# A change to a kernel

A Trainium2 kernel in raw Bass. Each change is traced through the code before it is run; then its result is given, and at the end why.

## The inputs

From the reference program:

~~~python
D_MODEL = 1024
BATCH = 1
SEQ = 128
DEPTH = 4
DEC_BATCH = 1
DEC_SEQ = 256
PAST_LEN = 128
GRID_W = 64
N_MIXERS = 3
N_ATTN_LAYERS = (DEPTH + 2) // 3
N_CONV_LAYERS = (DEPTH + 1) // 3
N_HGRN_LAYERS = DEPTH // 3
N_MOD = 9
N_NORMS = 6
D_FF = 2816
FFN_RES = 0.5
ATTN_HEADS = 16
ATTN_KV_HEADS = 4
ATTN_GROUPS = ATTN_HEADS // ATTN_KV_HEADS
HEAD_DIM = 64
ATTN_DIM = ATTN_HEADS * HEAD_DIM
WINDOW = 128
BLOCK = 128
ATTN_SCALE = HEAD_DIM ** -0.5
ROPE_BASE = 10000.0
ROPE_PAIRS_PER_AXIS = HEAD_DIM // 4
CONV_WIDTH = 3
HGRN_HEADS = 8
HGRN_DK = 128
HGRN_DV = D_MODEL // HGRN_HEADS
HGRN_FD = HGRN_HEADS * HGRN_DK
CHUNK = 16
EPS = 1e-6
kernel_name = 'hybrid_diffusion_prefix_trunk_step'
_drawn_inputs = setup_inputs
def setup_inputs(seed: int = 0) -> dict:
    key = jax.random.key(seed)
    ks = jax.random.split(key, 24)
    nrm = lambda k, shape, s: jax.random.normal(k, shape, jnp.float32) * s
    D = D_MODEL
    qkv_dim = ATTN_DIM + 2 * ATTN_KV_HEADS * HEAD_DIM
    return {
        'x_prompt': nrm(ks[0], (BATCH, SEQ, D), 1.0),
        'x_sample': nrm(ks[1], (DEC_BATCH, DEC_SEQ, D), 1.0),
        'cache_k': nrm(ks[2], (DEC_BATCH, N_ATTN_LAYERS, PAST_LEN, ATTN_KV_HEADS, HEAD_DIM), 1.0),
        'cache_v': nrm(ks[3], (DEC_BATCH, N_ATTN_LAYERS, PAST_LEN, ATTN_KV_HEADS, HEAD_DIM), 1.0),
        'state_hgrn': nrm(ks[4], (DEC_BATCH, N_HGRN_LAYERS, 2, HGRN_HEADS, HGRN_DK, HGRN_DV), 0.5),
        'c': nrm(ks[5], (DEC_BATCH, D), 1.0),
        'c_ctx': nrm(ks[6], (D,), 1.0),
        'w_ada': nrm(ks[7], (DEPTH, D, N_MOD * D), 0.5 * D ** -0.5),
        'b_ada': nrm(ks[8], (DEPTH, N_MOD * D), 0.01),
        'norm_g': 1.0 + nrm(ks[9], (DEPTH, N_NORMS, D), 0.05),
        'w_ffn_in': nrm(ks[10], (DEPTH, 2, D, 2 * D_FF), D ** -0.5),
        'w_ffn_out': nrm(ks[11], (DEPTH, 2, D_FF, D), D_FF ** -0.5),
        'w_attn_qkv': nrm(ks[12], (N_ATTN_LAYERS, D, qkv_dim), D ** -0.5),
        'w_attn_o': nrm(ks[13], (N_ATTN_LAYERS, ATTN_DIM, D), ATTN_DIM ** -0.5),
        'attn_sink': nrm(ks[14], (N_ATTN_LAYERS, ATTN_HEADS), 1.0),
        'w_conv_in': nrm(ks[15], (N_CONV_LAYERS, D, 3 * D), D ** -0.5),
        'conv_w': nrm(ks[16], (N_CONV_LAYERS, CONV_WIDTH, D), CONV_WIDTH ** -0.5),
        'conv_b': nrm(ks[17], (N_CONV_LAYERS, D), 0.01),
        'w_conv_out': nrm(ks[18], (N_CONV_LAYERS, D, D), D ** -0.5),
        'w_hgrn_in': nrm(ks[19], (N_HGRN_LAYERS, D, 3 * HGRN_FD + 2 * D), D ** -0.5),
        'hgrn_lb': nrm(ks[20], (2, DEPTH, HGRN_FD), 1.0),
        'hgrn_norm_g': 1.0 + nrm(ks[21], (N_HGRN_LAYERS, HGRN_DV), 0.05),
        'w_hgrn_out': nrm(ks[22], (N_HGRN_LAYERS, D, D), D ** -0.5),
    }
def setup_inputs(seed=0):
    import zlib
    import numpy as np
    out = dict(_drawn_inputs(seed))
    spreads = {}
    factors = {'state_hgrn': 8.0, 'attn_sink': 8.0, 'conv_b': 22.205, 'hgrn_norm_g': 17.066}
    for name, (base, spread) in spreads.items():
        noise = np.random.default_rng([zlib.crc32(name.encode()), seed]).standard_normal(out[name].shape)
        drawn = base * np.exp(spread * noise) if base else spread * noise
        out[name] = jnp.asarray(drawn.astype(out[name].dtype))
    for name, factor in factors.items():
        out[name] = (out[name] * factor).astype(out[name].dtype)
    return out
~~~

## The kernel

This version passes the check below. Parts that the changes do not touch are left out, as marked.

~~~python
from contextlib import ExitStack
import numpy as np
import concourse.bass as bass
from concourse import mybir
F32 = mybir.dt.float32
F32R = mybir.dt.float32r
I32 = mybir.dt.int32
ALU = mybir.AluOpType
ACT = mybir.ActivationFunctionType
AX_X = mybir.AxisListType.X
P = 128
D = 1024
DC = D // P
TP, TS = 128, 256
T = TP + TS
# ... lines 16 to 20 left out
HEADS, KVH, HD = 16, 4, 64
# ... lines 22 to 26 left out
HT = 11
SLOT = HT * P
ADA_COLS = 2 * P
LEVELS = 7
CREDIT = 4
# ... lines 32 to 37 stand in the diff
CORE_AT = 6
def host_constants():
    ident = np.eye(P, dtype=np.float32)
    sel = np.zeros((P, 8), np.float32)
    for q in range(4):
# ... lines 43 to 60 left out
        for kt in range(2):
# ... lines 62 to 80 left out
def build(nc, ins, outs, n_sub=12):
# ... lines 82 to 88 left out
    def at_a(f):
        return 0 if f == 0 else 3 * f - 1 if f <= FC - 3 else 56 + 2 * (f - FC + 3)
# ... lines 91 to 128 left out
    for s in range(N_SUB):
        mine, srcs = ffn_blocks(s) if sub_kind[s] == "ffn" else mixer_blocks(s)
        first_block.append(len(blocks))
        at = len(blocks)
        for ph in mine:
            ph.block0, ph.use0 = at, list(uses)
            at += 4 * ph.groups
            if ph.kind != "qkv":
                uses = [u + (ph.groups if ph.kind != "hgrn" else
                             sum(hgrn_bank(p) == j for p in range(4 * ph.groups))) for j, u in enumerate(uses)]
        in_blocks.append(at - len(blocks))
        use_end.append(list(uses))
        phases.append(mine)
        blocks += srcs
    first_block.append(len(blocks))
    def n_blocks(s):
        return first_block[s + 1] - first_block[s]
    def ffn_number(s):
        return sub_kind[:s].count("ffn")
# ... lines 148 to 175 stand in the diff
    def mod_cols(u):
        return slice(u * DC, (u + 1) * DC)
    def norm_col(s, post):
        return (s // 3 * N_NORMS + (s % 3) * 2 + post) * DC
    at = [16544]
    end_of_sbuf = 229344
    def place(name, shape, dt, offset=None):
        size = int(np.prod(shape[1:])) * 4
        size = (size + 31) // 32 * 32
        if offset is None:
            offset = at[0]
            at[0] += size
            assert at[0] <= end_of_sbuf, (name, at[0])
        return nc.alloc_sbuf_tensor_at(name, shape, dt, offset=offset)
# ... lines 190 to 203 left out
    h_end = at[0]
    raw = place("raw", [P, RAW, D], F32)
    w_hi = place("w_hi", [P, RING, D], F32R)
    w_lo = place("w_lo", [P, RING, D], F32R)
    x_at = at[0]
    at[0] += 67584
    x_end = at[0]
    o_hi = place("o_hi", [P, DC, T], F32R, x_at)
    o_lo = place("o_lo", [P, DC, T], F32R, x_at + 4 * DC * T)
    h2_hi = place("h2_hi", [P, H2, T], F32R, x_at)
    h2_lo = place("h2_lo", [P, H2, T], F32R, x_at + 4 * H2 * T)
    span = (x_at + 2 * 4 * DC * T, x_end)
    put = pool_of(span)
    og = put("og", [P, 2, D])
# ... lines 218 to 223 stand in the diff
    ada_raw = place("ada_raw", [P, DC // 2, D], F32)
    ring_end = at[0]
    g_rows = place("g_rows", [P, 2, D], F32)
    tmp = place("tmp", [P, 4, T], F32)
    junk = [tmp[:, :, :].rearrange("p a b -> p (a b)")[:, n * D // 2:(n + 1) * D // 2] for n in range(3)]
    ada_rows = place("ada_rows", [P, ADA_COLS], F32)
    base_k = place("base_k", [P, P + 40], F32)
    ident, sel, quad = base_k[:, 0:P], base_k[:, P:P + 8], base_k[:, P + 8:P + 40]
    ones = place("ones", [P, P], F32)
    mod = place("mod", [P, DEPTH * N_MOD * DC, 2], F32)
    b_cols = place("b_cols", [P, DEPTH * N_MOD * DC], F32)
    g_cols = place("g_cols", [P, DEPTH * N_NORMS * DC], F32)
    misc = place("misc", [P, 113], F32)
    CW, CB, CC, CX, LB, NG = 0, 24, 32, 40, 48, 112
    cond = place("cond", [P, DC, 32], F32)
    s_cols = place("s_cols", [P, DC, 2], F32)
    g_out = place("g_out", [P, 2, DC], F32)
    small = place("small", [P, 32], F32)
# ... lines 242 to 244 left out
    free_at = at[0]
    g_dram = nc.dram_tensor("g_dram", [N_SUB, 2, DC, P], F32, kind="Internal").ap()
    psum_stack = ExitStack()
    psum = [psum_stack.enter_context(nc.psum_tensor(f"bank{n}", [P, 512], F32)) for n in range(8)]
    sem_stack = ExitStack()
    def sem(name):
        return sem_stack.enter_context(nc.semaphore(name))
    raw_landed = [sem(f"raw_landed{n}") for n in range(RAW)]
    w_hi_made, w_lo_made, block_done = sem("w_hi_made"), sem("w_lo_made"), sem("block_done")
    bank_free = [sem(f"bank_free{n}") for n in range(4)]
# ... lines 255 to 261 stand in the diff
    g_written, g_landed = sem("g_written"), sem("g_landed")
    acc_done, squares_made, og_made, o_var_made, o_r_made = (
        sem("acc_done"), sem("squares_made"), sem("og_made"), sem("o_var_made"), sem("o_r_made"))
    h_lo_last, y_made, y_var_made, y_r_made, hn_made, hn_turned = (
        sem("h_lo_last"), sem("y_made"), sem("y_var_made"), sem("y_r_made"), sem("hn_made"), sem("hn_turned"))
    hf_low, hf_high = sem("hf_low"), sem("hf_high")
    h_low_made, h_high_made, h_lo_made = sem("h_low_made"), sem("h_high_made"), sem("h_lo_made")
    consts_in, consts_set = sem("consts_in"), sem("consts_set")
    vec_in, x_in = sem("vec_in"), sem("x_in")
    turn_done, turn_copied_v, turn_copied_a = sem("turn_done"), sem("turn_copied_v"), sem("turn_copied_a")
    cond_made = sem("cond_made")
    out_stored = sem("out_stored")
    def stores_until(s):
        return 2 * sub_kind[:s].count("attn")
    def need(eng, signal, n):
        if n > 0:
            eng.wait_ge(signal, n)
# ... lines 279 to 285 left out
    mix_hi_made, o_lo_made = sem("mix_hi_made"), sem("o_lo_made")
# ... lines 287 to 296 left out
    vt = put("vt", [P, NT, KVH * HD])
    pt2 = put("pt2", [P, KEYS])
    kc = put("kc", [P, KVH, P])
    vc = put("vc", [P, KVH * HD])
# ... lines 301 to 308 left out
    pt = [pt01[:, 0, :], pt01[:, 1, :], pt2[:, :]]
# ... lines 310 to 322 left out
    attn_in, attn_turned, attn_turn_copied = sem("attn_in"), sem("attn_turned"), sem("attn_turn_copied")
    rope_rot, k_dup_done, k_dup_copied = sem("rope_rot"), sem("k_dup_done"), sem("k_dup_copied")
    rope_cos, rope_sin, rope_add = sem("rope_cos"), sem("rope_sin"), sem("rope_add")
    sink8_made, score_done, score_read, neg_made = sem("sink8_made"), sem("score_done"), sem("score_read"), sem("neg_made")
    prob_made, soft_step, p_normed, pt_done = sem("prob_made"), sem("soft_step"), sem("p_normed"), sem("pt_done")
    pt_copied_v, pt_copied_a, pv_done = sem("pt_copied_v"), sem("pt_copied_a"), sem("pv_done")
    qkv_taken = sem("qkv_taken")
# ... lines 330 to 334 left out
    conv_step = sem("conv_step")
# ... lines 336 to 353 left out
    DECAYS = [2 * T - (2 * T >> lv) - T for lv in range(1, LEVELS + 2)]
# ... lines 355 to 357 left out
    SCORE, BYTOKEN, OUT = 2, 4, 6
# ... lines 359 to 372 left out
    def per_slot(name):
        return [sem(f"{name}{z}") for z in range(2)]
    mask_in, lb_step, sig_made = sem("mask_in"), sem("lb_step"), sem("sig_made")
# ... lines 376 to 388 left out
    def sp_core_start(sp, s):
        if sub_kind[s] == "attn":
            a = attn_number(s)
            sp.wait_ge(sums_made, sum_number[units_end[s - 1] - 1])
# ... lines 393 to 396 left out
            sp.dma_start(vc[:, :], W["cache_v"][0, a].rearrange("s g d -> s (g d)")).then_inc(attn_in, 16)
            sp.dma_start(sink[:, :], W["attn_sink"][a:a + 1, :].to_broadcast([P, HEADS])).then_inc(attn_in, 16)
        elif sub_kind[s] == "hgrn":
            sp_hgrn_start(sp, s)
    def sp_core(sp, s):
        if sub_kind[s] == "attn":
# ... lines 403 to 405 left out
            sp.dma_start(outs["new_v"][0, a].rearrange("s g d -> s (g d)"), vt[:, 0, :]).then_inc(out_stored, 16)
# ... lines 407 to 421 left out
    def pe_attn(pe, s, first_two, in_block, out_part):
        mm = nc.tensor.matmul
# ... lines 424 to 431 left out
        def turn_values():
            pe.wait_ge(qkv_taken, taken + 5)
            pe.wait_ge(k_dup_copied, KVH * (a + 1))
            for n in range(NT + 1):
                for c in range(2):
                    src = qkv[:, DC + 2 + c, n * P:(n + 1) * P] if n < NT else qkv[:, DC + c, 0:P]
                    at = 2 * (n % 2) + c
# ... lines 439 to 441 left out
        def dup(g):
# ... lines 443 to 446 left out
            else:
                pe.wait_ge(qkv_taken, taken + 2)
                pe.wait_ge(k_dup_copied, KVH * a + g - 1)
            mm(psum[4 + (g + 1) % 2][:, 0:T], dup_m[g % 2], qkv[:, DC + g // 2, :], start=True,
               stop=True).then_inc(k_dup_done, 1)
        def rotate(n):
# ... lines 453 to 460 left out
            mm(psum[rope_bank(n)][:, 0:TS], stat, qkv[:, src, TP:T], start=True, stop=True).then_inc(rope_rot, 1)
        def scores(j):
            g = 2 * j // (HEADS // KVH)
            pe.wait_ge(rope_add, ROPE * a + Q_AT[j] + 1)
            pe.wait_ge(k_dup_copied, KVH * a + g + 1)
            if j == 0:
                pe.wait_ge(qkv_taken, taken + 5)
            else:
                pe.wait_ge(score_read, HEADS * a + 2 * j)
# ... lines 470 to 475 left out
            for x, half in enumerate(halves):
                mm(psum[2 * x][:, TS:T], q[x][1], kc[half, g, :], start=True, stop=True)
            for x, half in enumerate(halves):
                mm(psum[2 * x + 1][:, TS:T], q[x][2], kc[half, g, :], start=True, stop=True)
            for x, half in enumerate(halves):
                mm(psum[2 * x][:, T:T + P], q[x][0], kd[half, g, 0:TP], start=True, stop=True).then_inc(score_done, 1)
        def turn_probs(h):
            n = HEADS * a + h
# ... lines 484 to 486 left out
            else:
                pe.wait_ge(pt_copied_v, n)
                pe.wait_ge(pt_copied_a, n)
            for k in range(KT_ALL):
# ... lines 491 to 519 stand in the diff
        dup(0)
        pe.wait_ge(qkv_taken, taken + 1)
        rotate(0)
        rotate(1)
        in_block(b0 + 3, qkv_bank(3))
# ... lines 525 to 532 left out
        scores(0)
        for j in range(DC - 1):
            pe.wait_ge(rope_sin, ROPE * a + FIRST_ROPES + j - (1 if j == 0 else 0))
            in_block(b0 + FIRST_ROPES + j, 7)
            if j == 0:
# ... lines 538 to 546 stand in the diff
        turn_probs(HEADS - 4)
        values(DC - 3)
        turn_probs(HEADS - 3)
        pe.wait_ge(score_read, HEADS * (a + 1))
        out_part(0, range(2))
        turn_probs(HEADS - 2)
        out_part(1, range(2))
        values(DC - 2)
        turn_probs(HEADS - 1)
        out_part(2, range(2))
        values(DC - 1)
        for c in range(DRAIN):
            out_part(c, range(2, NT))
    def act_attn(act, s, split):
        A = nc.scalar.activation
        a, mi, b0 = attn_number(s), mixer_number(s), first_block[s]
        def take(p):
            act.wait_ge(block_done, b0 + p + 1)
            A(qkv[:, QKV_CHUNKS[p], :], psum[qkv_bank(p)][:, 0:T], ACT.Copy).then_inc(qkv_taken, 1)
        def copy_cache():
            act.wait_ge(attn_turned, 3 * a + 1)
            A(kc[:, :, :].rearrange("p g s -> p (g s)"), psum[4][:, :], ACT.Copy).then_inc(attn_turn_copied, 1)
        def copy_values():
            act.wait_ge(attn_turned, 3 * a + 2)
            A(vt[:, 0:2, :].rearrange("p n d -> p (n d)"), psum[4][:, :], ACT.Copy).then_inc(attn_turn_copied, 1)
            act.wait_ge(attn_turned, 3 * a + 3)
            A(vt[:, 2, :], psum[5][:, 0:2 * P], ACT.Copy).then_inc(attn_turn_copied, 1)
            A(k_new[:, :], psum[5][:, 2 * P:4 * P], ACT.Copy).then_inc(attn_turn_copied, 1)
        def copy_key(g):
            act.wait_ge(k_dup_done, KVH * a + g + 1)
            A(kd[:, g, :], psum[4 + (g + 1) % 2][:, 0:T], ACT.Copy).then_inc(k_dup_copied, 1)
        def copy_probs(h):
            act.wait_ge(pt_done, HEADS * a + h + 1)
            if h >= 3:
                act.wait_ge(pv_done, DC * a + (h - 3) // 2 + 1)
            A(pt[h % 3][:, 0:512], psum[4][:, :], ACT.Copy).then_inc(pt_copied_a, 1)
            if h % 2 == 0:
                A(pt[h % 3][:, 512:KEYS], psum[5][:, 0:KEYS - 512], ACT.Copy).then_inc(pt_copied_v, 1)
        def probs(h):
            act.wait_ge(neg_made, HEADS * a + h + 1)
            if h >= 3:
                act.wait_ge(pt_done, HEADS * a + h - 2)
# ... lines 589 to 594 left out
        def output(c):
            act.wait_ge(pv_done, DC * a + c + 1)
            act.wait_ge(o_lo_made, DC * mi + c - 1 + CREDIT)
            A(tmp[:, 2 + c % 2, :], psum[6][:, 0:T], ACT.Copy)
            A(o_hi[:, c, :], psum[6][:, 0:T], ACT.Copy).then_inc(mix_hi_made, 1)
# ... lines 600 to 636 left out
    def dve_attn(dve, s, split):
        V = nc.vector
        a, b0 = attn_number(s), first_block[s]
        def rope(n):
            dve.wait_ge(rope_rot, ROPE * a + n + 1)
            V.tensor_tensor(rope_tmp[:, n % 2, :], psum[rope_bank(n)][:, 0:TS], sin_t, ALU.mult).then_inc(rope_sin, 1)
            dve.wait_ge(rope_cos, ROPE * a + n + 1)
            dve.wait_ge(rope_sin, ROPE * a + n + 1)
            V.tensor_tensor(rope_dst(n), rope_dst(n), rope_tmp[:, n % 2, :], ALU.add).then_inc(rope_add, 1)
        def maxima(h):
# ... lines 647 to 658 left out
            V.tensor_scalar(soft[:, x, 3:6], soft[:, x, 0:3], -SCALE, None, ALU.mult).then_inc(neg_made, 1)
        def copy_probs(h):
            dve.wait_ge(pt_done, HEADS * a + h + 1)
            if h >= 3:
                dve.wait_ge(pv_done, DC * a + (h - 3) // 2 + 1)
            V.tensor_copy(pt[h % 3][:, 512:KEYS], psum[5][:, 0:KEYS - 512]).then_inc(pt_copied_v, 1)
        def normalize(h):
            n, x = HEADS * a + h, h % 2
            dve.wait_ge(prob_made, n + 1)
            V.tensor_tensor(soft[:, x, 12:15], soft[:, x, 6:9], soft[:, x, 9:12], ALU.add).then_inc(soft_step, 1)
# ... lines 669 to 702 left out
    def gp_attn(gp, s):
        G = nc.gpsimd
        a, mi = attn_number(s), mixer_number(s)
        def cosine(n):
            kind, i = ROPE_ORDER[n]
            gp.wait_ge(rope_rot, ROPE * a + n + 1)
            if kind == "k":
                gp.wait_ge(k_dup_copied, KVH * a + i + 1)
# ... lines 711 to 725 left out
        A = nc.scalar.activation
# ... lines 727 to 733 left out
        V = nc.vector
# ... lines 735 to 803 left out
    def pe_hgrn(pe, s, first_two, in_block, out_part):
        mm = nc.tensor.matmul
# ... lines 806 to 865 left out
        def end_state(z, i):
            pe.wait_ge(kt_copied[z], i + 1)
            vt = values_of(2 * i + z)
# ... lines 869 to 872 left out
        def output(z, i):
# ... lines 874 to 877 left out
            out, vt, x, sc = psum[OUT + z], values_of(2 * i + z), far_scores(2 * i + z), hg_q[:, 2 * i + z, :]
# ... lines 879 to 946 left out
        A = nc.scalar.activation
        act.wait_ge(lb_step, 2)
        A(lb_exp[:, :, :, :], lb_exp[:, :, :, :], ACT.Exp).then_inc(lb_step, 1)
    def act_hgrn(act, s, split):
        A = nc.scalar.activation
# ... lines 952 to 964 left out
        def keys(z, i):
            need(act, kr_turned[z], i)
            for d in range(DIRS):
                evacuated(act, s, SLOTS * i + 2 + 2 * d + z)
                A(hg_kr[z][:, d, :], hg_f[d][:, 2 * i + z, :], ACT.Identity, bias=ones[:, 0:1],
                  scale=-1.0).then_inc(k_init[z], 1)
# ... lines 971 to 975 left out
        def values(z, i):
            act.wait_ge(v_turned[z], i + 1)
            A(hg_v[:, 2 * i + z, :], psum[BYTOKEN + z][:, 0:T], ACT.Copy).then_inc(vt_copied[z], 1)
# ... lines 979 to 1034 left out
    def dve_lower_bound(dve):
        V = nc.vector
        row = misc[:, LB:LB + DIRS * DEPTH * HG].rearrange("p (d l c) -> p d l c", d=DIRS, l=DEPTH)
        def cols(n):
# ... lines 1039 to 1054 left out
    def dve_hgrn(dve, s, split):
        V = nc.vector
        mi = mixer_number(s)
        ph = phases[s][0]
        def evacuate(p):
# ... lines 1060 to 1068 left out
            elif kind == "q":
                V.scalar_tensor_tensor(out=hg_q[:, h, :], in0=bank, scalar=P ** -0.5, in1=sig,
                                       op0=ALU.mult, op1=ALU.mult).then_inc(freed, 1)
            else:
                V.tensor_tensor(hg_g[:, h, :], bank, sig, ALU.mult).then_inc(freed, 1)
        def queries(z, i):
            need(dve, o_done[z], i)
            evacuated(dve, s, SLOTS * i + 4 + z)
            for d in range(DIRS):
                V.tensor_tensor(hg_qp[z][:, d, :], hg_q[:, 2 * i + z, :], hg_f[d][:, 2 * i + z, :],
                                ALU.mult).then_inc(q_step[z], 1)
        def level(z, i, lv):
# ... lines 1081 to 1085 left out
            for d in range(DIRS):
                part = halves(hg_qp[z][:, d, :], 1 << lv)[:, :, 1 - d]
                V.tensor_tensor(part, part, decay(z, d, h, lv, d), ALU.mult).then_inc(q_step[z], 1)
# ... lines 1089 to 1095 left out
        def far(z, i):
# ... lines 1097 to 1099 left out
            for d in range(DIRS):
                part = hg_qp[z][:, d, (2 - d) * P:(3 - d) * P]
                at = DECAYS[LEVELS - 1] + 1 + d
                V.tensor_scalar(part, part, hg_t[z][:, d, at:at + 1], None, ALU.mult).then_inc(q_step[z], 1)
        def gate(z, i):
# ... lines 1105 to 1108 left out
            V.scalar_tensor_tensor(out=tmp[:, 2 + z, :], in0=psum[OUT + z][:, 0:T], scalar=misc[:, NG:NG + 1],
                                   in1=hg_g[:, h, :], op0=ALU.mult, op1=ALU.mult).then_inc(o_gated[z], 1)
        def norm_variance(z, i):
            dve.wait_ge(o_var[z], i + 1)
            V.tensor_scalar(hg_r[z][:, 0:NT], psum[OUT + z][:, T:T + NT], 1.0 / P, EPS, ALU.mult,
                            ALU.add).then_inc(var_read[z], 1)
        def norm_diagonal(z, i):
            dve.wait_ge(root_made[z], i + 1)
            V.tensor_tensor(hg_v[:, 2 * i + z, :].rearrange("p (t q) -> p t q", t=NT),
                            ident.unsqueeze(1).to_broadcast([P, NT, P]),
                            hg_r[z][:, 4:4 + NT].unsqueeze(2).to_broadcast([P, NT, P]),
                            ALU.mult).then_inc(o_dg_made[z], 1)
        def norm_output(z, i):
            dve.wait_ge(o_spread[z], i + 1)
            dve.wait_ge(o_gated[z], i + 1)
            V.tensor_tensor(tmp[:, 2 + z, :], psum[OUT + z][:, 0:T], tmp[:, 2 + z, :], ALU.mult).then_inc(o_step[z], 1)
# ... lines 1125 to 1162 left out
    def gp_hgrn_core(gp, s):
# ... lines 1164 to 1166 left out
        def level(z, i, lv):
# ... lines 1168 to 1172 left out
            if lv == 0:
                for d in range(DIRS):
                    f = hg_f[d][:, h, :].rearrange("p (n two) -> p n two", two=2)
                    G.tensor_tensor(hg_t[z][:, d, 0:DECAYS[1]], f[:, :, 0], f[:, :, 1],
                                    ALU.mult).then_inc(t_step[z], 1)
            else:
                gp.wait_ge(t_step[z], T_STEPS * i + 1 + lv)
                t = hg_t[z][:, :, DECAYS[lv - 1]:DECAYS[lv]].rearrange("p d (n two) -> p d n two", two=2)
                G.tensor_tensor(hg_t[z][:, :, DECAYS[lv]:DECAYS[lv + 1]], t[:, :, :, 0], t[:, :, :, 1],
                                ALU.mult).then_inc(t_step[z], 1)
            for d in range(DIRS):
                part = halves(hg_kr[z][:, d, :], 1 << lv)[:, :, d]
                G.tensor_tensor(part, part, decay(z, d, h, lv, 1 - d), ALU.mult).then_inc(k_step[z], 1)
# ... lines 1186 to 1206 left out
    blk = block_ctx.__enter__()
# ... lines 1208 to 1220 left out
    @blk.sync
    def _(sp):
        def load_block(b):
            need(sp, w_lo_made, b - RAW + 1)
            src = blocks[b]
            dst = raw[:, b % RAW, :]
            if len(src.shape) == 3:
                dst = dst.rearrange("p (k n) -> p k n", n=P)
            sp.dma_start(dst, src).then_inc(raw_landed[b % RAW], 16)
        def load_ada(u, k):
            n = slab_number[u, k]
# ... lines 1232 to 1238 stand in the diff
            sp.dma_start(g_dram[s].rearrange("g c p -> p (g c)"), g_out[:, :, :].rearrange("p g c -> p (g c)"),
                         allow_slow_non_contiguous=True).then_inc(g_written, 16)
        def read_gains(s):
            sp.wait_ge(g_written, 16 * (s + 1))
            need(sp, og_made, 2 * NT * s)
            src = g_dram[s:s + 1].rearrange("s g c p -> s (g c p)").to_broadcast([P, 2 * D])
# ... lines 1245 to 1255 stand in the diff
                for u, k in slabs.get(b, ()):
                    if s > 0 and sub_kind[s - 1] == "attn":
                        sp.wait_ge(pv_done, DC * (attn_number(s - 1) + 1))
                    load_ada(u, k)
# ... lines 1260 to 1270 left out
            if sub_kind[s] == "attn":
                sp_core(sp, s)
                sp.wait_ge(prob_made, HEADS * (attn_number(s) + 1))
                sp.wait_ge(pt_done, HEADS * attn_number(s) + HEADS - 1)
# ... lines 1275 to 1303 left out
    def _(pe):
        mm = nc.tensor.matmul
# ... lines 1306 to 1361 left out
        def out_block(s, c, b, tiles=range(NT)):
            pe.wait_ge(w_lo_made, b + 1)
            out_ready(s, c)
            hi, lo = moving_out(s, c)
# ... lines 1366 to 1377 left out
        def out_tail(s, chunks, b):
# ... lines 1379 to 1381 left out
            for t in range(NT):
                for n, i in late_last if t == 0 else order:
# ... lines 1384 to 1386 left out
                    hi, lo = moving_out(s, chunks[i])
# ... lines 1388 to 1404 left out
        def ada_half(half, bank, slab):
            for n in range(DC // 2):
                k = (half % 2) * (DC // 2) + n
                for q in range(4):
                    last = mm(psum[bank][32 * q:32 * q + 32, 0:ADA_COLS], cond[:, k, :],
                              slab(n)[:, q * ADA_COLS:(q + 1) * ADA_COLS], start=(n == 0), stop=(n == DC // 2 - 1),
                              tile_position=(0, 32 * q))
            last.then_inc(ada_used, 1)
        def fold_columns(u, bank):
            pe.wait_ge(sums_made, sum_number[u])
# ... lines 1415 to 1426 left out
        def slab_landed(half):
            def slab(n):
                number = slab_number[half // 2, half % 2 * (DC // 2) + n]
                pe.wait_ge(ada_landed[number % (DC // 2)], 16 * (number // (DC // 2) + 1))
                return ada_raw[:, number % (DC // 2), :]
            return slab
        def ffn(s):
            b0, n0 = first_block[s], FC * ffn_number(s)
            folds = folds_of(s)
            for f in range(FC):
# ... lines 1437 to 1448 left out
                if f in folds and f < FC - 1:
                    pe.wait_ge(mods_made, folds[f] + 1)
# ... lines 1451 to 1490 left out
        for half in range(4):
# ... lines 1492 to 1495 left out
            def slab(n, half=half):
                pe.wait_ge(ada_first_in[4 * half + n], 16)
                return ada_first[4 * half + n]
            ada_half(half, 6, slab)
# ... lines 1500 to 1505 stand in the diff
            if sub_kind[s] == "ffn":
                ffn(s)
            else:
                mixer(s)
    @blk.scalar
    def _(act):
        A = nc.scalar.activation
        def split(b):
            if b >= len(blocks):
                return
# ... lines 1516 to 1521 stand in the diff
            need(act, ada_turned, u)
            A(ada_rows[:, :], psum[bank][:, 0:ADA_COLS], ACT.Copy).then_inc(rows_copied, 1)
        def ffn(s):
            b0, n0 = first_block[s], FC * ffn_number(s)
            split_to = 6
            for f in range(FC):
                for b in range(split_to, at_a(f) + 6):
                    split(b0 + b)
                split_to = max(split_to, at_a(f) + 6)
                act.wait_ge(block_done, b0 + at_a(f) + 1)
                need(act, b_read, n0 + f - 1)
# ... lines 1533 to 1538 stand in the diff
            b0, n_in = first_block[s], in_blocks[s]
            if sub_kind[s] == "attn":
                load_table(ACT.Exp)
                act_attn(act, s, split)
            for ph in phases[s]:
                if ph.kind == "hgrn":
                    act_hgrn(act, s, split)
# ... lines 1546 to 1587 left out
        def boundary(e):
# ... lines 1589 to 1607 left out
                modulate(e, 1, 1)
                modulate(e, 2, 1)
                modulate(e, 2, 0)
            else:
                for t in range(NT):
# ... lines 1613 to 1620 stand in the diff
                modulate(e, 2, 1)
                modulate(e, 2, 0)
            if e < N_SUB:
                for b in range(2, 6):
                    split(first_block[e] + b)
        def turn_copy(n, dst, src):
            act.wait_ge(turn_done, n + 1)
            A(dst, src, ACT.Copy).then_inc(turn_copied_a, 1)
        bias_rows = W["b_ada"].rearrange("l (r p) -> (l r) p", p=P)
        gain_rows = W["norm_g"].rearrange("l n (r p) -> (l n r) p", p=P)
        for n, (src, r0, nr) in enumerate(((bias_rows, 0, 128), (bias_rows, 128, 128), (bias_rows, 256, 32),
# ... lines 1632 to 1637 left out
        A(cond[:, :, 0], misc[:, CX:CX + DC], ACT.Silu).then_inc(cond_made, 1)
        A(cond[:, :, 1], misc[:, CC:CC + DC], ACT.Silu).then_inc(cond_made, 1)
# ... lines 1640 to 1646 left out
    @blk.vector
    def _(dve):
        V = nc.vector
        def split(b):
            if b >= len(blocks):
                return
# ... lines 1653 to 1658 stand in the diff
            dve.wait_ge(rows_copied, u + 1)
            V.tensor_tensor(ada_rows[:, :], psum[bank][:, 0:ADA_COLS], ada_rows[:, :], ALU.add).then_inc(rows_made, 1)
# ... lines 1661 to 1681 stand in the diff
            V.tensor_tensor(mod[:, mod_cols(u), :], psum[bank][:, at:at + 2 * DC].rearrange("p (c g) -> p c g", g=2),
# ... lines 1683 to 1689 stand in the diff
                    for b in range(split_to, at_a(f) + 7):
                        split(b0 + b)
                    split_to = max(split_to, at_a(f) + 7)
                dve.wait_ge(a_read, n0 + f + 1)
                dve.wait_ge(block_done, b0 + at_b(f) + 1)
                need(dve, h2_lo_made, n0 + f - 1)
                V.tensor_tensor(tmp[:, 2 + f % 2, :], psum[7][:, 0:T], tmp[:, f % 2, :], ALU.mult).then_inc(b_read, 1)
                dve.wait_ge(b_read, n0 + f + 1)
                if f >= H2:
                    dve.wait_ge(block_done, b0 + at_o(f - H2) + 1)
# ... lines 1700 to 1709 stand in the diff
            b0, n_in = first_block[s], in_blocks[s]
            for ph in phases[s]:
                if ph.kind == "hgrn":
                    dve_hgrn(dve, s, split)
                elif ph.kind == "qkv":
                    dve_attn(dve, s, split)
                if ph.kind in ("hgrn", "qkv"):
                    continue
                for i in range(ph.groups):
                    for half in range(2):
                        dve_mix(dve, ph, i, half)
                        p = ph.block0 - b0 + 4 * i + 2 * half
                        split(b0 + p + 6)
# ... lines 1723 to 1725 left out
        def variance(ss, var, t, made):
            V.tensor_scalar(var[:, t:t + 1], ss[:, 2 * t:2 * t + 1], EPS, ss[:, 2 * t + 1:2 * t + 2], ALU.add,
                            ALU.add).then_inc(made, 1)
        def gated(e, t, n):
# ... lines 1730 to 1732 left out
            V.tensor_tensor(og[:, t % 2, columns(n)], psum[2 * t + n][:, :], g_rows[:, group_of(t), columns(n)],
                            ALU.mult).then_inc(og_made, 1)
# ... lines 1735 to 1737 left out
        def residual(e, t):
            dve.wait_ge(og_made, 2 * (NT * (e - 1) + t) + 2)
            dve.wait_ge(o_r_made, NT * (e - 1) + t + 1)
            for n in range(2):
                V.scalar_tensor_tensor(out=y[:, t, columns(n)], in0=og[:, t % 2, columns(n)],
                                       scalar=o_r[:, t:t + 1], in1=y[:, t, columns(n)], op0=ALU.mult,
                                       op1=ALU.add).then_inc(y_made, 1)
# ... lines 1745 to 1747 left out
        def normed(e, t):
# ... lines 1749 to 1751 left out
            for n in range(2):
                V.tensor_scalar(hn[:, t % 2, columns(n)], y[:, t, columns(n)], y_r[:, t:t + 1], None,
                                ALU.mult).then_inc(hn_made, 1)
# ... lines 1755 to 1769 left out
        def lo_last(e, half):
            t, ks = NT - 1, slice(4 * half, 4 * half + 4)
# ... lines 1772 to 1775 left out
        def boundary(e):
            if e == 0:
                for t in range(NT):
                    y_variance(e, t)
                for t in range(NT):
                    normed(e, t)
# ... lines 1782 to 1789 stand in the diff
                hi_last(e, 0)
                hi_last(e, 1)
                lo_last(e, 1)
                lo_last(e, 0)
# ... lines 1794 to 1832 left out
        V.memset(cond[:, :, :], 0.0).then_inc(cond_made, 1)
        V.memset(ones[:, :], 1.0).then_inc(consts_set, 1)
        V.memset(m_half, -0.5).then_inc(consts_set, 1)
# ... lines 1836 to 1849 left out
    def _(gp):
        G = nc.gpsimd
        cols_n = [0]
        def scale_gains(s):
# ... lines 1854 to 1858 left out
            G.tensor_tensor(s_cols[:, :, :], mod[:, mod_cols(3 * s + 1), :], g, ALU.mult).then_inc(cols_step, 1)
            gp.wait_ge(cols_step, n)
            G.tensor_tensor(s_cols[:, :, :], s_cols[:, :, :], g, ALU.add).then_inc(s_ready, 1)
        def out_gains(s):
# ... lines 1863 to 1866 left out
            if s % 3 == 1:
                G.tensor_tensor(g_out[:, :, :], m, g, ALU.mult).then_inc(g_ready, 1)
                return
            n = cols_n[0] = cols_n[0] + 1
            G.tensor_tensor(g_out[:, :, :], m, g, ALU.mult).then_inc(cols_step, 1)
            gp.wait_ge(cols_step, n)
            G.tensor_scalar(g_out[:, :, :], g_out[:, :, :], 0.5, None, ALU.mult).then_inc(g_ready, 1)
# ... lines 1874 to 1931 left out
        gp.wait_ge(consts_set, 2)
# ... lines 1933 to 1959 left out
~~~

## The check

Each version is built for the chip and then run in the instruction-level simulator with its race detector on. The run must end, and the outputs must be finite and agree with the reference within bounds. A version can fail by a data race, a semaphore race, a deadlock, NaN or inf, wrong values, a read of memory that it has not written, or a refusal by the build. The simulator fills memory that was never written with NaN and refuses most reads of bytes that still belong to an earlier tile.

## Change 1, to the kernel above

~~~diff
--- before.py
+++ after.py
@@ -32,6 +32,7 @@
 RAW, RING, H2 = 4, 6, 4
 TAIL = 4
 DRAIN = 3
+UNREAD = 20
 HGRN_KINDS = ("q", "ff", "fb", "v", "g")
 HGRN_COLUMNS = ("q", "v", "ff", "fb", "g")
 SLOTS = 2 * len(HGRN_KINDS)
@@ -148,28 +149,28 @@
     units_of = {0: (2, 8), 1: (8, 8), 2: (8, 13), 3: (13, 17), 4: (17, 17), 5: (17, 22), 6: (22, 26), 7: (26, 26),
                 8: (26, 31), 9: (31, 36), 10: (36, 36), 11: (36, 36)}
     units_end = [units_of[s][1] for s in range(12)]
-    FOLD_F = 4
-    SIX = (4, 3, 3, 3, 4, 3)
-    def unit_steps(s):
+    FOLD_F, SPREAD_F = 4, 20
+    def slab_steps(s):
         u0, u1 = units_of[s]
-        steps = SIX if u1 - u0 == len(SIX) else (FOLD_F,) * (u1 - u0)
-        return [(u0 + i, sum(steps[:i]), n) for i, n in enumerate(steps)]
-    def sums_of(s):
-        return {f0 + n: u for u, f0, n in unit_steps(s)}
+        steps = {}
+        for i in range((u1 - u0) * (DC - 1)):
+            n, k = divmod(i, DC - 1)
+            f = i * SPREAD_F // ((u1 - u0) * (DC - 1)) if (u1 - u0) * FOLD_F > SPREAD_F else FOLD_F * n + k // 2
+            if k == 0:
+                steps.setdefault(f, []).append((u0 + n, 0))
+            steps.setdefault(f, []).append((u0 + n, k + 1))
+        return steps
+    def slabs_at(s, f):
+        return slab_steps(s).get(f, [])
     def folds_of(s):
-        return {f + 1: u for f, u in sums_of(s).items()}
-    def slabs_at(s, f):
-        for u, f0, n in unit_steps(s):
-            if f0 <= f < f0 + n:
-                each = -(-DC // n)
-                return [(u, k) for k in range((f - f0) * each, min(DC, (f - f0 + 1) * each))]
-        return []
-    slab_number, fold_number, sum_number = {}, {}, {}
+        return {f + 1: u for f, slabs in slab_steps(s).items() for u, k in slabs if k == DC - 1}
+    slab_number, fold_number, sum_number, slab_order = {}, {}, {}, []
     for s in range(N_SUB):
         for u in range(*units_of[s]):
             for k in range(DC):
-                slab_number[u, k] = len(slab_number)
-                fold_number[u, k] = 2 * len(slab_number)
+                slab_number[u, k] = len(slab_order)
+                slab_order.append((u, k))
+                fold_number[u, k] = 2 * ((DC - 1) * len(sum_number) + k)
             sum_number[u] = len(sum_number) + 1
     def ada_src(u, k):
         return W["w_ada"][u // N_MOD, k * P:(k + 1) * P, (u % N_MOD) * D:(u % N_MOD + 1) * D]
@@ -218,6 +219,7 @@
     hn = put("hn", [P, 2, D])
     hf = put("hf", [P, NT, DC, P])
     fold = place("fold", [P, 2, D], F32, x_end - 2 * D * 4)
+    fold = [fold, place("fold_odd", [P, 2, D], F32, x_at + 4 * 2 * H2 * T)]
     fold_sums = place("fold_sums", [P, 2, D // 32], F32, x_end - 2 * D * 4 - 2 * D // 32 * 4)
     span_rest = (span[0] + 7 * D * 4, x_end)
     ring_at = at[0]
@@ -255,7 +257,7 @@
     a_read, b_read, h2_hi_made, h2_lo_made = sem("a_read"), sem("b_read"), sem("h2_hi_made"), sem("h2_lo_made")
     ada_landed = [sem(f"ada_landed{n}") for n in range(DC // 2)]
     ada_first_in = [sem(f"ada_first_in{n}") for n in range(2 * DC)]
-    fold_made, sums_made = sem("fold_made"), sem("sums_made")
+    fold_begun, fold_made, sums_made = sem("fold_begun"), sem("fold_made"), sem("sums_made")
     ada_used, rows_copied, rows_made = sem("ada_used"), sem("rows_copied"), sem("rows_made")
     ada_turned, mods_made = sem("ada_turned"), sem("mods_made")
     s_ready, g_ready, cols_step = sem("s_ready"), sem("g_ready"), sem("cols_step")
@@ -491,29 +493,35 @@
                 last = nc.tensor.transpose(psum[4 + k // 4][:, k % 4 * P:(k % 4 + 1) * P],
                                            pr[h % 3][:, k * P:(k + 1) * P], ident)
             last.then_inc(pt_done, 1)
-        def values(c):
-            g = 2 * c // (HEADS // KVH)
+        def values_ready(c):
             pe.wait_ge(pt_copied_v, HEADS * a + 2 * c + 2)
             pe.wait_ge(pt_copied_a, HEADS * a + 2 * c + 2)
             if c == 0:
                 pe.wait_ge(rope_sin, ROPE * a + FIRST_ROPES)
             else:
                 pe.wait_ge(mix_hi_made, DC * mi + c)
-            cols = slice(g * HD, (g + 1) * HD)
-            key = [vt[:, 1, cols], vt[:, 2, cols], vc[:, cols]]
+        def context_values(c):
+            cols = slice(2 * c // (HEADS // KVH) * HD, (2 * c // (HEADS // KVH) + 1) * HD)
             for x in range(2):
                 lo = HD * x
                 mm(psum[6][lo:lo + HD, 0:P], vt[:, 0, cols], pt[(2 * c + x) % 3][:, 3 * P:4 * P], start=True,
                    stop=True, tile_position=(0, lo))
-            for blk in range(2):
-                for k in range(3):
-                    kt = 4 * blk + k
-                    for x in range(2):
-                        lo = HD * x
-                        last = mm(psum[6][lo:lo + HD, (1 + blk) * P:(2 + blk) * P], key[k],
-                                  pt[(2 * c + x) % 3][:, kt * P:(kt + 1) * P], start=(k == 0), stop=(k == 2),
-                                  tile_position=(0, lo))
-            last.then_inc(pv_done, 1)
+        def sample_values(c, blk):
+            cols = slice(2 * c // (HEADS // KVH) * HD, (2 * c // (HEADS // KVH) + 1) * HD)
+            for k, key in enumerate((vt[:, 1, cols], vt[:, 2, cols], vc[:, cols])):
+                kt = 4 * blk + k
+                for x in range(2):
+                    lo = HD * x
+                    last = mm(psum[6][lo:lo + HD, (1 + blk) * P:(2 + blk) * P], key,
+                              pt[(2 * c + x) % 3][:, kt * P:(kt + 1) * P], start=(k == 0), stop=(k == 2),
+                              tile_position=(0, lo))
+            if blk == 1:
+                last.then_inc(pv_done, 1)
+        def values(c):
+            values_ready(c)
+            context_values(c)
+            sample_values(c, 0)
+            sample_values(c, 1)
         first_two(s, (0, 1))
         in_block(b0 + 2, qkv_bank(2))
         turn_cache()
@@ -538,9 +546,13 @@
                 turn_values()
             else:
                 turn_probs(2 * j - 2)
+            if j >= 2:
+                values_ready(j - 2)
+                context_values(j - 2)
+                sample_values(j - 2, 0)
             rotate(FIRST_ROPES + j)
             if j >= 2:
-                values(j - 2)
+                sample_values(j - 2, 1)
             if j >= 1:
                 turn_probs(2 * j - 1)
             scores(j + 1)
@@ -1232,7 +1244,11 @@
             if n < DC // 2:
                 sp.wait_ge(ada_used, 1)
             else:
-                sp.wait_ge(fold_made, 2 * (n - DC // 2 + 1))
+                u_held, k_held = slab_order[n - DC // 2]
+                if k_held == 0:
+                    sp.wait_ge(fold_begun, 2 * sum_number[u_held])
+                else:
+                    sp.wait_ge(fold_made, fold_number[u_held, k_held])
             sp.dma_start(ada_raw[:, n % (DC // 2), :], ada_src(u, k)).then_inc(ada_landed[n % (DC // 2)], 16)
         def write_gains(s):
             sp.wait_ge(g_ready, s + 1)
@@ -1245,11 +1261,14 @@
             sp.dma_start(g_rows[:, :, :].rearrange("p g d -> p (g d)"), src).then_inc(g_landed, 16)
         def sub_layer(s):
             b0 = first_block[s]
-            slabs = {}
+            slabs, used_at, at = {}, [], 0
             if sub_kind[s] == "ffn":
                 for f in range(FC):
                     for n, slab in enumerate(slabs_at(s, f)):
-                        slabs.setdefault(at_a(f) + 3 + n, []).append(slab)
+                        free = at_a(used_at[-(DC // 2)]) + 7 if len(used_at) >= DC // 2 else 0
+                        at = max(at, at_a(f) + 3 + min(n, 1), free)
+                        slabs.setdefault(at, []).append(slab)
+                        used_at.append(f)
             for b in range(n_blocks(s)):
                 if s > 0 or b >= 4:
                     load_block(b0 + b)
@@ -1500,6 +1519,9 @@
             if half % 2 == 1:
                 need(pe, mods_made, half // 2)
                 ada_turn(half // 2, 7)
+        pe.wait_ge(consts_set, 1)
+        for _ in range(UNREAD):
+            mm(psum[6][:, 0:P], ident, ones[:, :], start=True, stop=True)
         pe.wait_ge(mods_made, 2)
         first_tile(0)
         for s in range(N_SUB):
@@ -1516,6 +1538,13 @@
             act.wait_ge(raw_landed[b % RAW], 16 * (b // RAW + 1))
             need(act, block_done, b - RING + 1)
             A(w_hi[:, b % RING, :], raw[:, b % RAW, :], ACT.Copy).then_inc(w_hi_made, 1)
+        def fold_first(u):
+            n = slab_number[u, 0]
+            act.wait_ge(ada_landed[n % (DC // 2)], 16 * (n // (DC // 2) + 1))
+            need(act, sums_made, sum_number[u] - 2)
+            for g in range(2):
+                A(fold[u % 2][:, g, :], ada_raw[:, n % (DC // 2), :], ACT.Copy,
+                  scale=cond[:, 0, g:g + 1]).then_inc(fold_begun, 1)
         def ada_copy(half, bank):
             u = half // 2
             act.wait_ge(ada_used, 2 * u + 1)
@@ -1533,6 +1562,9 @@
                 A(tmp[:, f % 2, :], psum[6][:, 0:T], ACT.Silu).then_inc(a_read, 1)
                 split(b0 + split_to)
                 split_to += 1
+                for u, k in slabs_at(s, f):
+                    if k == 0:
+                        fold_first(u)
             for b in range(split_to, n_blocks(s) + 2):
                 split(b0 + b)
         def mixer(s):
@@ -1613,8 +1645,6 @@
                     y_squares(e, t)
                 ada_copy(0, 6)
                 ada_copy(2, 6)
-                split(0)
-                split(1)
                 for t in range(NT - 1):
                     modulate(e, t, 0)
                     modulate(e, t, 1)
@@ -1653,6 +1683,9 @@
             dve.wait_ge(w_hi_made, b + 1)
             V.tensor_tensor(w_lo[:, b % RING, :], raw[:, b % RAW, :], w_hi[:, b % RING, :].bitcast(F32),
                             ALU.subtract).then_inc(w_lo_made, 1)
+        def round_first(b):
+            dve.wait_ge(raw_landed[b % RAW], 16 * (b // RAW + 1))
+            V.tensor_copy(w_hi[:, b % RING, :], raw[:, b % RAW, :]).then_inc(w_hi_made, 1)
         def ada_add(half, bank):
             u = half // 2
             dve.wait_ge(ada_used, 2 * u + 2)
@@ -1661,21 +1694,19 @@
         def fold_slab(u, k):
             n = slab_number[u, k]
             dve.wait_ge(ada_landed[n % (DC // 2)], 16 * (n // (DC // 2) + 1))
-            if k == 0:
-                need(dve, sums_made, sum_number[u] - 1)
             for g in range(2):
-                slab, c, acc = ada_raw[:, n % (DC // 2), :], cond[:, k, g:g + 1], fold[:, g, :]
-                if k == 0:
-                    V.tensor_scalar(acc, slab, c, None, ALU.mult).then_inc(fold_made, 1)
+                acc = fold[u % 2][:, g, :]
+                if k == 1:
+                    dve.wait_ge(fold_begun, 2 * sum_number[u] - 1 + g)
                 else:
                     dve.wait_ge(fold_made, fold_number[u, k] - 3 + g)
-                    V.scalar_tensor_tensor(out=acc, in0=slab, scalar=c, in1=acc, op0=ALU.mult,
-                                           op1=ALU.add).then_inc(fold_made, 1)
+                V.scalar_tensor_tensor(out=acc, in0=ada_raw[:, n % (DC // 2), :], scalar=cond[:, k, g:g + 1], in1=acc,
+                                       op0=ALU.mult, op1=ALU.add).then_inc(fold_made, 1)
         def fold_sum(u):
             dve.wait_ge(fold_made, fold_number[u, DC - 1])
             need(dve, ada_turned, u)
-            V.tensor_reduce(fold_sums[:, :, :], fold[:, :, :].rearrange("p g (b i) -> p g b i", i=32), AX_X, ALU.add,
-                            apply_transpose=True).then_inc(sums_made, 1)
+            V.tensor_reduce(fold_sums[:, :, :], fold[u % 2][:, :, :].rearrange("p g (b i) -> p g b i", i=32), AX_X,
+                            ALU.add, apply_transpose=True).then_inc(sums_made, 1)
         def mod_add(u, bank, at=0):
             dve.wait_ge(ada_turned, u + 1)
             bias = b_cols[:, mod_cols(u)].unsqueeze(2).to_broadcast([P, DC, 2])
@@ -1683,7 +1714,7 @@
                             bias, ALU.add).then_inc(mods_made, 1)
         def ffn(s):
             b0, n0 = first_block[s], FC * ffn_number(s)
-            sums, folds = sums_of(s), folds_of(s)
+            folds = folds_of(s)
             split_to = 6
             for f in range(FC):
                 if f > 0:
@@ -1700,10 +1731,11 @@
                 V.tensor_copy(h2_hi[:, f % H2, :], tmp[:, 2 + f % 2, :]).then_inc(h2_hi_made, 1)
                 if f in folds:
                     mod_add(folds[f], 6, T)
-                if f in sums:
-                    fold_sum(sums[f])
                 for u, k in slabs_at(s, f):
-                    fold_slab(u, k)
+                    if k > 0:
+                        fold_slab(u, k)
+                    if k == DC - 1:
+                        fold_sum(u)
             for b in range(split_to, n_blocks(s) + 2):
                 split(b0 + b)
         def mixer(s):
@@ -1782,8 +1814,9 @@
                 for u in range(2):
                     ada_add(2 * u + 1, 6)
                     mod_add(u, 7)
-                for u in range(2):
-                    split(u)
+                for b in range(2):
+                    round_first(b)
+                    split(b)
                 for t in range(NT - 1):
                     hi_of(e, t, 0)
                     hi_of(e, t, 1)
~~~

### Trace

1. Hunks in order.
   - `UNREAD = 20`: a constant.
   - Slab schedule: `slab_steps` replaces `unit_steps` and `sums_of`. `fold_number` now counts seven DVE slabs per unit, and `slab_order` is new.
   - `fold` becomes a pair, with `fold_odd` at `x_at + 4 * 2 * H2 * T`.
   - New semaphore `fold_begun`.
   - `values(c)` is split into parts (bank 6), with `rotate` moved between them.
   - `load_ada` picks `fold_begun` or `fold_made`.
   - SP slab positions are recomputed.
   - PE adds 20 matmuls into bank 6.
   - ACT gains `fold_first` and calls it in `ffn`. ACT loses `split(0)` and `split(1)` at boundary 0.
   - DVE gains `round_first`, which writes `w_hi` and increments `w_hi_made`. `fold_slab` and `fold_sum` change, and boundary 0 calls `round_first(b); split(b)`.

2. Schedule by hand.
   - For s=0 there are six units: 6*4 > 20, so f = i*20//42. Unit ends i=6,13,20,27,34,41 give f=2,6,9,12,16,19, and folds at 3,7,10,13,17,20.
   - With five units 20 > 20 is false, so the ends are 4n+3 and the folds 4,8,12,16,20.
   - All folds lie below FC-1 = 21. The sum still comes at fold step minus one, as in the old code. This closes.

3. Do the counts fit?
   - `fold_number[u, k] = 2 * (7m + k)`. For unit 2 (m=0), k=1 waits `fold_begun` ≥ 1 for g=0 and ≥ 2 for g=1.
   - k=2 waits `fold_made` ≥ 4-3 = 1, then 2. k=7 ends at 14, and `fold_sum` waits 14.
   - Unit 3 (m=1) has k=1 ending at 16, and k=2 waits 15.
   - The first write of unit 4 waits `sums_made` ≥ 3-2 = 1, the sum of unit 2, which shares `fold[0]`. This closes.

4. Does `fold_odd` overlap live bytes?
   - `h2_hi` and `h2_lo` take 2*4*4*384 = 12288 bytes, so `fold_odd` spans x_at+12288 to x_at+20480.
   - That is inside `o_lo` (12288 to 24576) and before `og`. Folds run only in ffn.
   - ACT reaches `fold_first` after `block_done` of the ffn's own first block, and PE finishes the mixer's matmuls before that.
   - In the other direction PE waits for the last `sums_made` at f=20 or earlier, before the next mixer. This closes against `o_lo`.
   - The even half keeps its old bytes.

5. Slab reuse. n%4 equals k%4.
   - Slab k=4 waits `fold_begun` for its own unit's k=0, and `ada_landed[0]` is then one step higher.
   - ACT waits 16*(2m+1) for k=0, and DVE waits 16*(2m+2) for k=4. The second DMA is issued only after the first is read, so no wait has two possible meanings.

6. Can SP block DVE or ACT?
   - For a slab whose slot was used at step f', SP stands after `load_block(at_a(f') + 7)`.
   - At step f' ACT needs blocks up to `at_a(f') + 6`, and DVE splits below `at_a(f) + 7`. Those are loaded already.
   - Trip f=1 of s=0: slabs 4 and 5, `free` = 7. `load_block(7)` needs block 3 split, which the boundary does. A middle trip has free = at_a(f-1)+7 = at_a(f)+4.
   - The last is f=19, at_a = 56, position 59 or 60, inside the sub-layer.
   - ACT has published `a_read` and its split before `fold_first`, so DVE can reach step f. No cycle.

7. `A(..., ACT.Copy, scale=cond[:, 0, g:g + 1])`: the Trainium skill's page on ScalarE lets scale be a [P,1] pointer, so the operand is legal. `cond` is long written by then.

8. Attention split.
   - `rotate` now sits before `sample_values(j-2, 1)`. `pv_done` is incremented only at blk 1, on the last matmul.
   - Rows and columns of the groups in bank 6 are disjoint or complete before the next opens: blk 0 closes its k=2 before blk 1. `rotate` writes `rope_bank(n)`, whose definition is left out.
   - The old order had `rotate` before all of `values`, and bank 7 is named for that `in_block`. If the rotation were in bank 6 it would have collided with the values before too. No failure follows from the printed lines.

9. The 20 matmuls into bank 6.
   - `ones` is the first `consts_set` increment on DVE, so ≥ 1 means it is written.
   - Bank 6 held the ada halves, read by `ada_copy` and `ada_add`. The last `ada_turn(1, 7)` turns `ada_rows`, which DVE finishes after both reads.
   - Its wait is left out, but the row data cannot be turned soundly without it. Later groups use start=True. This appears closed.

10. `w_hi_made` had one incrementer: every block was rounded by ACT, in order, so the value b+1 named blocks 0..b. Now DVE increments it for blocks 0 and 1, and ACT for blocks 2 onward. Is ACT's first increment ordered after DVE's two?
    - ACT at e=0: `ada_copy(0, 6)`, `ada_copy(2, 6)`, modulates for tiles 0 and 1, `modulate(e, 2, 1)`, `modulate(e, 2, 0)`, then `split(2)` to `split(5)`.
    - `split(2)` waits `raw_landed[2]` ≥ 16, and `need(act, block_done, -3)` is empty. For b=5 the need is 0, also empty.
    - SP loads blocks 0 to 3 with no `w_lo_made` wait.
    - DVE at e=0: `mod_add(1, 7)`, then `round_first(0)`, `split(0)`, `round_first(1)`, `split(1)`, then `hi_of`.

11. Could modulate supply the order?
    - It needs the modulation columns (`mods_made` 2, `s_ready`), and DVE increments `mods_made` before `round_first(0)`, so that orders nothing after it.
    - `hf` has NT separate tiles, so tile 2 does not need `hi_of` to release a slot. The turned tiles come from PE before `first_tile(0)`.
    - The body of `modulate` is left out. The printed lines contain no edge from DVE's `round_first` to ACT's `split(2)`.

12. Consequence.
    - `dve.wait_ge(w_hi_made, b + 1)` with b=0 waits for ≥ 1. DVE's own copy gives 1, but so would ACT's `split(2)`.
    - The Trainium skill's page on VectorE says its drain does not make a same-engine read after write safe, so the wait has to name DVE's own write. With ACT's increment it does not.
    - Usually DVE's two copies land before six modulates, so the numbers would likely be right. The meaning of the count is nevertheless unordered.

13. Weighing. Folding, slab traffic, `fold_odd` and the bank 6 matmuls hold on the printed lines. The one fault is the shared `w_hi_made` at boundary 0. It depends on no hidden edge inside `modulate`, so it is probable but not certain. The forecast is a semaphore race on `w_hi_made`, met at the first weight blocks.

Verdict before the run: it fails with a semaphore race (chance of passing: 38 in 100).

### Result

The version passed the check. It also gave the right result on a Trainium2 chip.

## Why change 1 passed

A near version deadlocked:

~~~text
DeadlockException: Deadlock detected!
simulate(): machine quiescent with 19 timeline(s) still parked — deadlock:
  core 0 I-180: parked on SemWait { wait: SyncWait { sync_type: semaphore, id: 135, ant_name: Some("fold_begun"), wait_mode: sem_ge_imm, wait_value: Some(2), wait_reg: None }, receive_overhead_ns: 0 }
  core 0 I-22134: parked on SemWait { wait: SyncWait { sync_type: semaphore, id: 102, ant_name: Some("raw_landed2"), wait_mode: sem_ge_imm, wait_value: Some(32), wait_reg: None }, receive_overhead_ns: 4 }
[cut]
~~~

From that version to this one:

~~~diff
--- before.py
+++ after.py
@@ -1262,9 +1262,12 @@
         def sub_layer(s):
             b0 = first_block[s]
-            slabs = {}
+            slabs, used_at, at = {}, [], 0
             if sub_kind[s] == "ffn":
                 for f in range(FC):
                     for n, slab in enumerate(slabs_at(s, f)):
-                        slabs.setdefault(at_a(f) + 3 + n, []).append(slab)
+                        free = at_a(used_at[-(DC // 2)]) + 7 if len(used_at) >= DC // 2 else 0
+                        at = max(at, at_a(f) + 3 + min(n, 1), free)
+                        slabs.setdefault(at, []).append(slab)
+                        used_at.append(f)
             for b in range(n_blocks(s)):
                 if s > 0 or b >= 4:
~~~

The change could most easily have broken where SP waits for a slab slot while ACT still needs weights from SP. In sub-layer 0, slabs 0 to 3 belong to f=0 and slab 4 to f=1.

The near version placed slab 4 at `at_a(f) + 3 + n`, which is 2+3+0 = 5. SP would load block 5, then wait in `load_ada` for `fold_begun` ≥ 2·1 = 2. Both increments come from ACT's `fold_first(2)`, which follows `split(b0 + split_to)` with `split_to` = 6. Block 6 uses `raw_landed[6 % 4]` and needs 16·(1+1) = 32. SP had not issued block 6, so each waited for the other. The message shows exactly these two waits, `fold_begun` 2 and `raw_landed2` 32. It names no engines, so assigning them to SP and ACT is an inference from the code.

The passing line `free = at_a(used_at[-(DC // 2)]) + 7` gives 0+7 = 7, so block 6 is loaded first. `max(at, ...)` also keeps slab order: the old rule put slab 4 at 5, ahead of slab 3 at 6. The deciding rule comes from the code and the message: an in-order issuer must not wait on a consumer before issuing what that consumer needs first.

The trace in hindsight. Steps 12 and 13 went wrong; step 10 reads the printed order and waits correctly. Step 11 says "The printed lines contain no edge from DVE's `round_first` to ACT's `split(2)`", and the forecast treats that as a missing order. Yet `split(2)` stands behind six `modulate` calls, whose waits the trace never established, so a finding was built from silence. The checker reported no race on `w_hi_made`; which edge orders it is not shown, and the pass proves nothing general about the chip. The printed code supported leaving this open, with a pass favoured.

Step 6 had already closed the real risk: its position 7 for slab 4 is right. It did not work out the old position 5, which would have shown why the +7 matters.

Step 8 missed that `rotate` now follows `values_ready(j - 2)`. Its probability-copy waits ask for 2j-2 copies, as `turn_probs(2 * j - 2)` already does for j≥2, but for j≥3 the `mix_hi_made` wait is new before `rotate`. Step 8 was right that a rotation in bank 6 "would have collided with the values before too". The old order issued `rotate` before any value matmul of that trip, but its `values` did not wait for DVE's `rope` of that rotation. The new order puts `rotate` between `sample_values(j - 2, 0)` and `sample_values(j - 2, 1)`, and it writes columns 0 to 255, where the context and first sample values lie. Whether the new order is safe therefore rests on `rope_bank`, which is not printed.

To carry over. When a DMA queue gains waits on a consumer's progress, compute for the first trips which block that consumer needs before its increment, and check that the queue issues it earlier. Do not turn an unproved ordering edge into a semaphore race.
